# A change to a kernel

A Trainium2 kernel in raw Bass for eight cores. Each change is traced through the code before it is run; then its result is given, and at the end why.

## The inputs

From the reference program:

~~~python
D_MODEL = 1024
BATCH = 1
SEQ = 1024
DEPTH = 2
CHUNK = 64
HEAD_DIM = 64
A_HEADS = 8
A_LEFT_CHUNKS = 8
A_MAX_REL = 256
B_Q_HEADS = 8
B_KV_HEADS = 2
B_GROUP = B_Q_HEADS // B_KV_HEADS
B_WINDOW = 128
B_LEFT_CHUNKS = B_WINDOW // CHUNK - 1
ROPE_THETA = 10000.0
RMS_EPS = 1e-6
WIDTH_A = A_HEADS * HEAD_DIM
WIDTH_B = B_Q_HEADS * HEAD_DIM
KV_WIDTH_B = B_KV_HEADS * HEAD_DIM
SPLITS = (WIDTH_A, WIDTH_A, WIDTH_A, WIDTH_A, WIDTH_B, KV_WIDTH_B, KV_WIDTH_B, WIDTH_B, D_MODEL, D_MODEL)
D_IN = sum(SPLITS)
kernel_name = "hybrid_chunked_relbias_swa_sink_gated_merge"
_drawn_inputs = setup_inputs
def setup_inputs(seed: int = 0) -> dict:
    key = jax.random.key(seed)
    ks = jax.random.split(key, 10)
    x = jax.random.normal(ks[0], (BATCH, SEQ, D_MODEL), jnp.float32)
    offsets = jax.random.randint(ks[1], (BATCH,), 0, 100000, dtype=jnp.int32)
    positions = offsets[:, None] + jnp.arange(SEQ, dtype=jnp.int32)[None, :]
    norm_g = 1.0 + 0.05 * jax.random.normal(ks[2], (DEPTH, D_MODEL), jnp.float32)
    w_in = jax.random.normal(ks[3], (DEPTH, D_MODEL, D_IN), jnp.float32) * D_MODEL ** -0.5
    rel_bias = 0.5 * jax.random.normal(ks[4], (DEPTH, A_HEADS, 2 * A_MAX_REL + 1), jnp.float32)
    sinks = 0.5 * jax.random.normal(ks[5], (DEPTH, B_Q_HEADS), jnp.float32)
    w_a_out = jax.random.normal(ks[6], (DEPTH, WIDTH_A, D_MODEL), jnp.float32) * WIDTH_A ** -0.5
    w_b_out = jax.random.normal(ks[7], (DEPTH, WIDTH_B, D_MODEL), jnp.float32) * WIDTH_B ** -0.5
    w_out = jax.random.normal(ks[8], (DEPTH, D_MODEL, D_MODEL), jnp.float32) * D_MODEL ** -0.5
    final_g = 1.0 + 0.05 * jax.random.normal(ks[9], (D_MODEL,), jnp.float32)
    return {"x": x, "positions": positions, "norm_g": norm_g, "w_in": w_in,
            "rel_bias": rel_bias, "sinks": sinks, "w_a_out": w_a_out,
            "w_b_out": w_b_out, "w_out": w_out, "final_g": final_g}
def setup_inputs(seed=0):
    import zlib
    import numpy as np
    out = dict(_drawn_inputs(seed))
    spreads = {}
    factors = {'norm_g': 6.359, 'sinks': 8.0}
    for name, (base, spread) in spreads.items():
        noise = np.random.default_rng([zlib.crc32(name.encode()), seed]).standard_normal(out[name].shape)
        drawn = base * np.exp(spread * noise) if base else spread * noise
        out[name] = __import__('jax').numpy.asarray(drawn.astype(out[name].dtype))
    for name, factor in factors.items():
        out[name] = (out[name] * factor).astype(out[name].dtype)
    return out
~~~

## The kernel

This version passes the check below. Parts that the changes do not touch are left out, as marked.

~~~python
from collections import namedtuple
from contextlib import ExitStack
import concourse.bass as bass
import numpy as np
from concourse import mybir
F32 = mybir.dt.float32
F32R = mybir.dt.float32r
I32 = mybir.dt.int32
ACT = mybir.ActivationFunctionType
ALU = mybir.AluOpType
CORES = 8
P = 128
DEPTH = 2
SEQ = 1024
D = 1024
CHUNK = 64
HD = 64
HEADS = 8
LEFT = {"A": 4, "B": 1}
A_MAX_REL = 256
WIDTH = HEADS * HD
# ... lines 22 to 29 left out
KC = D // P
ST = SEQ // P
HP = HEADS // 2
COL = dict(zip(("qA", "kA", "vA", "zA", "qB", "kB", "vB", "zB", "gA", "gB"),
               np.cumsum([0, WIDTH, WIDTH, WIDTH, WIDTH, WIDTH, KVW, KVW, WIDTH, D]).tolist()))
QT = ([3, 4, 5, 6, 7], [7])
KT = ([0, 1, 2, 3, 4, 5, 6, 7], [3, 4, 5, 6, 7])
KBT = ([2, 3, 4, 5, 6, 7], [6, 7])
NQ = [len(q) * P for q in QT]
NA = 3
# ... lines 40 to 47 stand in the diff
TAB_STEPS = 17
MASK_STEPS = 13
PI2 = (6.25, 135 / 2 ** 12, 237 / 2 ** 20)
PI2 += (2 * np.pi - sum(PI2),)
Unit = namedtuple("Unit", "g i l which p u m keys")
def plan_units():
    units = []
    for l in range(DEPTH):
        i = 0
        for which in "AB":
            for p in range(HP):
                for u in (range(2) if which == "A" else [None]):
                    for m in QT[l]:
                        keys = list(range(max(0, m - LEFT[which]), m + 1))
                        units.append(Unit(len(units), i, l, which, p, u, m, keys))
# ... lines 63 to 65 left out
OF_LAYER = [[t for t in UNITS if t.l == l] for l in range(DEPTH)]
END = [OF_LAYER[l][-1].g + 1 for l in range(DEPTH)]
FIRST_B = [[t for t in OF_LAYER[l] if t.which == "B"][0].i for l in range(DEPTH)]
# ... lines 69 to 82 left out
W = {(l, *b): l * NW + i for l in range(DEPTH) for i, b in enumerate(BLOCKS[l])}
# ... lines 84 to 97 left out
for n in range(2 * NW):
    FORMER[n] = held.get(slot(n))
# ... lines 100 to 102 left out
def add_piece(l, kind, a, b, blocks, tiles):
    PN[l, kind, a, b] = len(PIECES)
    PIECES.append(Piece(len(PIECES), l, kind, a, b, [W[(l, *x)] for x in blocks], tiles))
# ... lines 106 to 123 left out
def spread(l, pieces, first, last):
    chunks = [(n, c) for n in pieces for c in range(KC * len(PIECES[n].tiles))]
    steps = last - first + 1
    for s in range(steps):
        some = chunks[len(chunks) * s // steps:len(chunks) * (s + 1) // steps]
        for n in sorted({n for n, _ in some}):
            of = [c for m, c in some if m == n]
            FILL[l].setdefault(first + s, []).append((n, of[0], of[-1] + 1))
V_FIRST = [v_pieces(0, 0, HT[0]), None]
# ... lines 133 to 142 left out
V_FIRST[1] = [n for t in HT[1] for half in range(2) for n in v_pieces(1, half, [t])]
# ... lines 144 to 162 left out
for l in range(DEPTH):
# ... lines 164 to 181 left out
def staged_at(l, s):
    return [x.n for x in PIECES if x.l == l and x.kind in STAGED and ENDS.get(x.n) == s]
def out_at(l, s):
    return [x.n for x in PIECES if x.l == l and OUT_AT.get(x.n) == s]
FIRST_USE, LAST_PIECE = {}, {}
# ... lines 187 to 189 left out
for l in range(DEPTH):
    for s in sorted(FILL[l], reverse=True):
        for n, c, _ in FILL[l][s]:
            if c == 0:
                for w in PIECES[n].blocks:
                    FIRST_USE[w] = s
SPLIT_AT = [{}, {}]
for n, s in ((6, 2), (7, 4), (8, 8), (9, 12), (10, 19), (11, 24), (12, 26), (13, 27), (14, 30), (15, 32), (16, 37), (17, 38),
             (18, 41), (19, 42), (20, 46), (21, 47), (22, 49), (23, 50), (24, 52), (25, 53), (26, 56), (27, 58), (28, 60)):
    SPLIT_AT[0].setdefault(s, []).append(n)
LATE0 = 29
# ... lines 201 to 207 stand in the diff
EARLY = 6
def release_step(n):
    return ENDS.get(LAST_PIECE.get(FORMER[n]), -9)
LOAD_AT = [{}, {}]
for n in range(EARLY, LATE0):
    s = max(release_step(n), 42 if n in (20, 21) else -9)
    LOAD_AT[0].setdefault(max(s, -1), []).append(n)
LOADS1 = W[1, "qA", 2]
for n in range(LOADS1, OUT1):
    LOAD_AT[1].setdefault(max(release_step(n), -1), []).append(n)
LOAD_AT[1][12] += range(OUT1, OUT1 + 4)
BIAS_BUFS = 3
# ... lines 220 to 225 left out
for l in range(DEPTH):
    for b in range(2 * HP):
        z = OUT_AT[PN[0, "Z", b, 1]] if l == 0 else OUT_AT[PN[1, "Z2", b // 2, 0]]
        GATE_AT[l].setdefault(max(z + 1, last_unit(l, b) + LAG_Y), []).append(b)
def build(nc, x, positions, norm_g, weights, rel_bias, sinks, final_g, rope_freq, pad, out):
    ctx = ExitStack()
    with ctx:
# ... lines 233 to 253 left out
        table = at("table", [DEPTH * HEADS, TW], F32, 136)
        ext = at("ext", [DEPTH * HEADS, EXT], F32, 141)
# ... lines 256 to 259 left out
        q1_st = at("q1_st", [P, HEADS, 2, P], F32R, 144)
# ... lines 261 to 270 left out
        bias = [at(f"bias{i}", [P, SW], F32, 188 + 2.5 * i) for i in range(BIAS_BUFS)]
# ... lines 272 to 286 left out
        corner = at("corner", [P, 2, CHUNK], F32, 195.5)
        pad_bc = at("pad_bc", [P, SEQ], F32R, 196)
        pad_f = at("pad_f", [P, SEQ], F32, 196)
        mask_b = at("mask_b", [P, 6, P], F32, 200)
# ... lines 291 to 309 left out
        ext_dram = nc.dram_tensor("ext_dram", [DEPTH * HEADS, EXT + 1], F32, kind="Internal").ap()
        bias_dram = nc.dram_tensor("bias_dram", [DEPTH * HEADS, P, SW], F32, kind="Internal").ap()
# ... lines 312 to 316 left out
        bias_in = [sem(f"bias_in{i}") for i in range(BIAS_BUFS)]
        bias_out = [sem(f"bias_out{i}") for i in range(3)]
        (table_in, rope_in, sinks_in, norm_in, pad_in, gain_in, out_s, ext_ready, ext_out, ident_s, tab, tab_act, no_sq,
         masks_set, bias_set, hi_act, hi_pool, lo_pool, lo_dve, sq_done, ms_in, ms_done, rt_done, rs_done,
         xs_done, ht_ps, ht_hi, ht_lo, pj_done, pj_hi, pj_out, rope_m, rope_o, rt_ps, vb_hi, z2_tanh, z2_out, g2_out,
         qk_done, sk_done, mx_done, ex_done, ri_done, pr_done, tr_done, ph_done, pl_done, av_done, y_half, y_mid, y_done,
         zy_done, yg_h, yg_l, g_done, sig_done, yo_done, mm_done, mt_ps, mg_h, mg_l, o_done, x_new, fin_y) = [
             sem(n) for n in (
                 "table_in rope_in sinks_in norm_in pad_in gain_in out_s ext_ready ext_out ident_s tab tab_act no_sq "
                 "masks_set bias_set hi_act hi_pool lo_pool lo_dve sq_done ms_in ms_done rt_done rs_done "
                 "xs_done ht_ps ht_hi ht_lo pj_done pj_hi pj_out rope_m rope_o rt_ps vb_hi z2_tanh z2_out g2_out "
# ... lines 328 to 334 stand in the diff
        SPLIT_ORDER += [n for n in list(range(LATE1, OUT1)) + list(range(OUT1 + 4, 2 * NW)) if n not in SPLIT_ORDER]
        NTH = {n: i for i, n in enumerate(SPLIT_ORDER)}
        def so_far(engine, n):
            return sum(engine(a) == engine(n) for a in SPLIT_ORDER[:NTH[n] + 1])
        def hi_done(n):
            return {"act": hi_act, "pool": hi_pool}[hi_engine(n)], so_far(hi_engine, n)
# ... lines 341 to 389 left out
        def head(t):
            return t.l * HEADS + 2 * t.p + t.u
# ... lines 392 to 423 left out
        BIAS_HEADS = DEPTH * HEADS
# ... lines 425 to 433 left out
        def _(sp):
            x_v = x.rearrange("(m p) c -> p m c", p=P)
            def load(n):
                if FORMER[n] is not None:
                    sp.wait_ge(*used(FORMER[n]))
                elif n >= OUT1:
                    sp.wait_ge(av_done, OF_LAYER[1][FIRST_B[1]].g)
                elif n >= NW:
                    sp.wait_ge(o_done, len(O_UNITS[0]))
                    sp.wait_ge(ht_ps, HT0[1] + 2)
                elif n >= 18:
                    sp.wait_ge(av_done, OF_LAYER[0][FIRST_B[0]].g)
                raw, _, _ = w_parts(n)
                sp.dma_start(raw, weights[n // NW, block_id(n)]).then_inc(w_in[slot(n)], 16)
            def load_x(l, t):
                sp.dma_start(x_tile(l, t), x_v[:, t, :]).then_inc((x_in, x_res)[l][t], 16)
            def load_bias(h):
                sp.wait_ge(bias_out[0 if h < BIAS_BUFS else 1 if h < HEADS else 2], 16)
                sp.dma_start(bias[h % BIAS_BUFS][:, :], bias_dram[h]).then_inc(bias_in[h % BIAS_BUFS], 16)
            def bias_rows(i, first, end):
                src = bass.AP(ext_dram.tensor, first * (EXT + 1) + P - 1, [[EXT + 1, end - first], [-1, P], [1, SW]])
                sp.dma_start(bias_dram[first:end], src).then_inc(bias_out[i], 16)
# ... lines 456 to 474 stand in the diff
            sp.wait_ge(ext_out, 16)
            bias_rows(0, 0, BIAS_BUFS)
            for n in range(4, EARLY):
# ... lines 478 to 489 stand in the diff
                            sp.wait_ge(mx_done, former.g + 1)
                            load_bias(h)
            steps(0)
            for n in range(LATE0, NW - 2):
                load(n)
                if n == LATE0 + 8:
                    sp.wait_ge(yg_l, 2 * HP)
                    sp.dma_start(norm_row[1][:, :], norm_g[1:2].to_broadcast([P, D])).then_inc(norm_in, 16)
            sp.wait_ge(yo_done, 2 * KC)
            for t in QT[0]:
                load_x(1, t)
            sp.wait_ge(mg_l, KC)
            for h in range(HEADS, HEADS + BIAS_BUFS):
                load_bias(h)
            for n in range(NW - 2, LOADS1):
                load(n)
            steps(1)
            sp.wait_ge(qk_done, END[1])
            sp.dma_start(g_row[:, :], final_g.to_broadcast([P, D])).then_inc(gain_in, 16)
            for n in range(OUT1 + 4, 2 * NW):
                load(n)
            for half in range(2):
                sp.wait_ge(fin_y, half + 1)
                cols = slice(half * D // 2, (half + 1) * D // 2)
                sp.dma_start(out[:, cols], y_fin[:, cols]).then_inc(out_s, 16)
            sp.wait_ge(out_s, 32)
        @block.gpsimd
        def _(pool):
# ... lines 518 to 523 left out
            def split_hi(n):
                if hi_engine(n) == "pool":
                    raw, hi, _ = w_parts(n)
                    pool.wait_ge(*landed(n))
                    pool.tensor_scalar(hi, raw, 1.0, 1.0, ALU.mult, ALU.mult).then_inc(hi_pool, 1)
            def split_lo(n):
                if lo_engine(n) == "pool":
                    raw, hi, lo = w_parts(n)
                    pool.wait_ge(*hi_done(n))
                    pool.tensor_tensor(lo, raw, hi.bitcast(F32), ALU.subtract).then_inc(lo_pool, 1)
            def split(n):
                split_hi(n)
                split_lo(n)
            n_masks = [0]
            def step(ins):
                n_masks[0] += 1
                ins.then_inc(masks_set, 1)
                pool.wait_ge(masks_set, n_masks[0])
            def masks():
                early = slice(0, CHUNK)
                step(pool.memset(ones[:, :].bitcast(F32), 1.0))
                step(pool.memset(corner[:, :, :], 0.0))
                step(pool.memset(corner[CHUNK:P, 0, :], -BIG))
                step(pool.memset(corner[early, 1, :], -BIG))
# ... lines 548 to 557 stand in the diff
                b = bias[h % BIAS_BUFS][:, :]
                pool.wait_ge(bias_in[h % BIAS_BUFS], 16 * (h // BIAS_BUFS + 1))
                ends = b.rearrange("p (n c) -> p n c", c=CHUNK)[:, 0:SW // CHUNK:SW // CHUNK - 1, :]
                pool.tensor_tensor(ends, ends, corner[:, :, :], ALU.add).then_inc(bias_set, 1)
            def sinks_of(t):
                former = t.g - len(s_buf[t.l])
                if t.i >= len(s_buf[t.l]):
                    pool.wait_ge(tr_done, GROUP0[former + 1])
                h = t.l * HEADS + 2 * t.p
                pool.tensor_copy(s_pair(t)[:, :, 2 * P:2 * P + 1], nsink[:, h:h + 2].unsqueeze(2)).then_inc(sk_done, 1)
            def probs(t):
                i = t.g % 8
                pool.wait_ge(ri_done, t.g + 1)
                if t.which == "A":
                    s = s_of(t)[:, 0:len(t.keys) * P]
                    pool.tensor_scalar(s, s, rinv[:, i, 0:1], 1.0, ALU.mult, ALU.mult).then_inc(pr_done, 1)
                    return
                for u in range(2):
# ... lines 576 to 587 stand in the diff
                split(n)
            def steps(l):
                units = OF_LAYER[l]
                for s in range(STEP0[l], STEPS[l]):
# ... lines 592 to 604 stand in the diff
            for h in range(HEADS, HEADS + BIAS_BUFS):
                corners(h)
            for n in range(NW + 4, BEFORE1):
                split(n)
            steps(1)
            for n in SPLIT_ORDER[NTH[LATE1 + 3] + 1:]:
                split(n)
        @block.tensor
        def _(pe):
# ... lines 614 to 617 left out
            def h_transposes(l, i):
                pe.wait_ge(xs_done, HT0[l] + i + 1)
                if i >= 2:
                    pe.wait_ge(ht_lo, HT0[l] + i - 1)
                elif l == 1:
                    pe.wait_ge(x_new, 5 + i)
                t = HT[l][i]
                src = xs7[:, :] if l == 1 and t == QT[1][0] else x_tile(l, t)
                for k in range(KC):
                    mm = pe.transpose(flat(i % 2)[:, k * P:k * P + P], src[:, k * P:k * P + P], ident[:, :])
                mm.then_inc(ht_ps, 1)
            def bank_free(n):
# ... lines 630 to 634 left out
                elif m in OUT_NO:
                    pe.wait_ge(pj_out, OUT_NO[m])
                elif m in Z2_NO:
# ... lines 638 to 640 left out
            def piece(n, first, end):
                x = PIECES[n]
                if first == 0:
                    for w in x.blocks:
                        pe.wait_ge(*split_done(w))
                    bank_free(n)
                for c in range(first, end):
                    j, k = divmod(c, KC)
                    if x.tiles[0] is None:
                        mov = k_moving(x) if x.kind == "K" else h_cols(x.b)
                        mm = mm3(bank(n)[:, 0:mov[0].shape[2]], w_one(x.blocks[0], k), [v[:, k, :] for v in mov],
                                 k == 0, k == KC - 1)
                    else:
                        t = x.tiles[j]
                        if c == 0 and x.kind == "V" and n in V_FIRST[x.l]:
                            pe.wait_ge(ht_lo, HT0[x.l] + HT[x.l].index(t) + 1)
                        mm = mm3(bank(n)[:, 256 * j:256 * j + 256], [v[:, k, :] for v in h_rows(t)],
                                 w_pair(x.blocks[0], k), k == 0, k == KC - 1)
                if end == KC * len(x.tiles):
                    mm.then_inc(pj_done, 1)
# ... lines 661 to 669 left out
            def qk(t):
                if t.g == END[0]:
                    pe.wait_ge(ht_lo, HT0[1] + len(HT[1]))
                if t.i == 0 and t.l == 0:
                    pe.wait_ge(masks_set, MASK_STEPS)
                    pe.wait_ge(ht_lo, len(HT[0]))
                if t.which == "A":
# ... lines 677 to 686 left out
                    for a, b in ((0, 384), (384, own + P)):
                        dst = scores_psum(t)[:, a:b]
                        pe.matmul(dst, q[:, 0, :], k[:, k0 + a:k0 + b], start=True, stop=False)
                        if a < own:
                            end = min(b, own)
                            pe.matmul(scores_psum(t)[:, a:end], ones[:, :], pad_bc[:, t.keys[0] * P + a:t.keys[0] * P + end],
# ... lines 693 to 740 left out
            def steps(l):
                units = OF_LAYER[l]
                for s in range(STEP0[l], STEPS[l]):
# ... lines 744 to 747 left out
                    for n, first, end in FILL[l].get(s, ()):
                        piece(n, first, end)
# ... lines 750 to 779 left out
            def out_products():
                for f, (c, tiles) in enumerate(O_UNITS[0]):
# ... lines 782 to 789 left out
                        rows = slice((t - NA) * P, (t - NA + 1) * P)
                        for k in range(KC):
                            if f == 0 and j == 0:
                                pe.wait_ge(mg_l, k + 1)
                            mm = mm3(o_psum(0, f)[:, 256 * j:256 * j + 256], [v[:, k, rows] for v in mg[0]], w_pair(n, k),
                                     k == 0, k == KC - 1)
# ... lines 796 to 803 stand in the diff
            steps(0)
            gates_and_branches()
            out_products()
            h_transposes(1, 0)
            h_transposes(1, 1)
            for i in range(len(HT[1])):
                for half in range(2):
                    piece(V_FIRST[1][2 * i + half], 0, KC)
                if i + 2 < len(HT[1]):
                    h_transposes(1, i + 2)
# ... lines 814 to 855 left out
        def _(act):
# ... lines 857 to 863 left out
            def root(i):
                l, tiles, _ = ROOTS[i]
                at_ = slice(tiles[0], tiles[-1] + 1)
                act.wait_ge(ms_done, i + 1)
                act.activation(rms[:, l, at_], ssq[:, l, at_], ACT.Sqrt).then_inc(rt_done, 1)
            def split_hi(n):
                if hi_engine(n) == "act":
                    raw, hi, _ = w_parts(n)
                    act.wait_ge(*landed(n))
                    act.activation(hi, raw, copy).then_inc(hi_act, 1)
            def h_hi(l, i):
                t, no = HT[l][i], HT0[l] + i
                act.wait_ge(ht_ps, no + 1)
                act.activation(h_rows(t)[0], flat(i % 2).rearrange("p (k s) -> p k s", k=KC), copy).then_inc(ht_hi, 1)
            def evac_hi(n):
# ... lines 879 to 883 left out
                if x.kind == "V":
                    if x.l == 0 and x.a == 1 and x.tiles[0] < NA:
                        act.wait_ge(tab_act, 2)
                    elif x.l == 0 and x.a == 1:
# ... lines 888 to 890 left out
                elif x.kind == "K":
# ... lines 892 to 896 left out
                elif x.kind == "Q":
# ... lines 898 to 904 left out
                elif x.kind == "KV":
# ... lines 906 to 911 left out
                elif x.kind == "QB":
# ... lines 913 to 918 left out
                elif x.kind == "QA":
# ... lines 920 to 940 left out
            def staged_hi(n):
# ... lines 942 to 947 left out
                elif x.kind == "Z2":
# ... lines 949 to 982 left out
            def steps(l):
                units = OF_LAYER[l]
                for s in range(STEP0[l], STEPS[l]):
                    if 0 <= s < len(units):
                        exps(units[s])
                    for n in out_at(l, s):
                        {"Z2": z2_out_of, "G2": g2_out_of}.get(PIECES[n].kind, evac_hi)(n)
# ... lines 990 to 997 left out
                        act.activation(sin_t[:, :, :].rearrange("p m c -> p (m c)"), ang[:, 0, :], ACT.Sin).then_inc(tab_act, 1)
                        act.activation(cos_t[:, :, :].rearrange("p m c -> p (m c)"), ang[:, 1, :], ACT.Sin).then_inc(tab_act, 1)
                    for n in SPLIT_AT[l].get(s, ()):
                        split_hi(n)
                    if l == 1:
                        for b in GATE_AT[1].get(s - 1, ()):
# ... lines 1004 to 1013 stand in the diff
                elif step == "root":
                    root(i)
# ... lines 1016 to 1021 stand in the diff
                    evac_hi(V_FIRST[0][i])
            act.activation(warm[:, 1:2], warm[:, 0:1], ACT.Exp)
            steps(0)
            act.wait_ge(y_done, END[0])
            for b in range(2 * HP):
                gated_hi(0, b)
# ... lines 1028 to 1030 left out
                    wait(act, mm_done, 3 * (i - 1) + (1 if br == 0 else 3))
                    act.activation(halves(gate[br][:, :]), (GA, GB)[br], ACT.Tanh, scale=0.5).then_inc(sig_done, 1)
                act.wait_ge(mm_done, 3 * i + 3)
                act.activation(mg[0][0][:, i, :], merged[i % 2][:, :], copy, scale=0.5).then_inc(mg_h, 1)
            act.activation(warm[:, 1:2], warm[:, 0:1], ACT.Sqrt)
            for f, (c, tiles) in enumerate(O_UNITS[0]):
                act.wait_ge(x_new, f + 1)
# ... lines 1038 to 1046 stand in the diff
            for step, i in v1:
                if step == "hi":
                    h_hi(1, i)
                else:
                    evac_hi(V_FIRST[1][i])
                if (step, i) == ("hi", 4):
                    act.activation(warm[:, 1:2], warm[:, 0:1], ACT.Exp)
                if step == "v" and i in (5, 7):
                    split_hi(NW + i)
# ... lines 1056 to 1060 left out
            for n in range(LATE1 + 4, OUT1):
                split_hi(n)
            merged_hi(0)
            merged_hi(1)
            for n in range(OUT1 + 4, OUT1 + 6):
                split_hi(n)
            merged_hi(2)
            merged_hi(3)
            for n in range(OUT1 + 6, 2 * NW):
                split_hi(n)
            act.activation(warm[:, 1:2], warm[:, 0:1], ACT.Sqrt)
# ... lines 1072 to 1078 stand in the diff
            a0, a1 = ang[:, 0, :], ang[:, 1, :]
            tn, tn_i = turns[:, :], turns_i[:, :]
            def angle_step(i):
                if i == 0:
                    dve.wait_ge(rope_in, 32)
                    dve.wait_ge(xs_done, len(HT[0]))
                    ins = dve.tensor_copy(pos_f[:, :], pos_i[:, :])
                elif i == 1:
                    ins = dve.tensor_tensor(a0.rearrange("p (m c) -> p m c", m=ST),
                                            pos_f[:, :].unsqueeze(2).to_broadcast([P, ST, HALF]),
                                            freq[:, :].unsqueeze(1).to_broadcast([P, ST, HALF]), ALU.mult)
                elif i == 2:
                    ins = dve.tensor_scalar(tn, a0, 1 / (2 * np.pi), None, ALU.mult)
                elif i == 3:
                    ins = dve.tensor_copy(tn_i, tn)
                elif i == 4:
                    ins = dve.tensor_copy(tn, tn_i)
                elif i < 9:
                    ins = dve.scalar_tensor_tensor(out=a0, in0=tn, scalar=-PI2[i - 5], in1=a0, op0=ALU.mult, op1=ALU.add)
                elif i == 13:
                    ins = dve.tensor_scalar(a1, a0, np.pi / 2, None, ALU.add)
                elif i == 16:
                    ins = dve.tensor_scalar(ang[:, :, :], ang[:, :, :], 3.1415925, -3.1415925, ALU.min, ALU.max)
                else:
# ... lines 1103 to 1106 left out
                    else:
                        ins = dve.tensor_tensor(a, a, wrap[:, :], ALU.add)
                ins.then_inc(tab, 1)
            def bias_rows():
                dve.wait_ge(table_in, 16)
                far = SW - CHUNK * 2 + P - 1 - A_MAX_REL
                dve.tensor_scalar(ext[:, 0:far], table[:, TW - 1:TW].to_broadcast([DEPTH * HEADS, far]),
                                  1 / SCALE, None, ALU.mult).then_inc(ext_ready, 1)
                dve.tensor_scalar(ext[:, far:EXT], table[:, TW - 1:TW - 1 - (EXT - far):-1], 1 / SCALE, None,
                                  ALU.mult).then_inc(ext_ready, 1)
            def inverse_root(i):
                l, tiles, sq = ROOTS[i]
                at_ = slice(tiles[0], tiles[-1] + 1)
                ms, y, t = ssq[:, l, at_], rstd[:, l, at_], rsq[:, l, at_]
                dve.wait_ge(sq_done, sq)
                dve.tensor_reduce(ms, part_sq[:, l, at_, :], mybir.AxisListType.X, ALU.add).then_inc(ms_in, 1)
                dve.wait_ge(ms_in, i + 1)
                dve.tensor_scalar(ms, ms, 1 / D, EPS, ALU.mult, ALU.add).then_inc(ms_done, 1)
                dve.wait_ge(rt_done, i + 1)
                for j, ins in enumerate((
                        lambda: dve.reciprocal(y, rms[:, l, at_]),
                        lambda: dve.tensor_tensor(t, y, y, ALU.mult),
                        lambda: dve.tensor_tensor(t, t, ms, ALU.mult),
                        lambda: dve.tensor_scalar(t, t, -0.5, 1.5, ALU.mult, ALU.add),
                        lambda: dve.tensor_tensor(y, y, t, ALU.mult))):
                    ins().then_inc(rs_done, 1)
                    dve.wait_ge(rs_done, 5 * i + j + 1)
            def over_rms(l, i):
                t = HT[l][i]
                dst = xs7[:, :] if l == 1 and t == QT[1][0] else x_tile(l, t)
                dve.scalar_tensor_tensor(out=dst, in0=x_tile(l, t), scalar=rstd[:, l, t:t + 1], in1=norm_row[l][:, :],
                                         op0=ALU.mult, op1=ALU.mult).then_inc(xs_done, 1)
            def h_lo(l, i):
                hi, lo = h_rows(HT[l][i])
                dve.wait_ge(ht_hi, HT0[l] + i + 1)
                dve.tensor_tensor(lo, flat(i % 2).rearrange("p (k s) -> p k s", k=KC), hi.bitcast(F32),
                                  ALU.subtract).then_inc(ht_lo, 1)
            def split_lo(n):
                if lo_engine(n) == "dve":
                    raw, hi, lo = w_parts(n)
                    dve.wait_ge(*hi_done(n))
                    dve.tensor_tensor(lo, raw, hi.bitcast(F32), ALU.subtract).then_inc(lo_dve, 1)
            def evac_lo(n):
                x, ps = PIECES[n], bank(n)
                dve.wait_ge(pj_hi, OUT_NO[n])
                if x.kind == "V":
                    v = v_tile(x.l, x.a, x.tiles[0])
                    ins = dve.tensor_tensor(v[:, :, 1:3, :], ps[:, 0:256].rearrange("p (j u c) -> p j u c", j=2, u=2),
                                            v[:, :, 0:4:3, :].bitcast(F32), ALU.subtract)
                elif x.kind == "K":
                    cols = k_cols(x)
                    for u in range(2):
                        k = k_buffer(x)[u]
                        ins = dve.tensor_tensor(k[rows_of(1 - u), cols], ps[rows_of(u), 0:cols.stop - cols.start],
                                                k[rows_of(u), cols].bitcast(F32), ALU.subtract)
                elif x.kind == "Q":
                    cols = slice(320 * x.b, 320 * x.b + 320)
                    for u in range(2):
                        q, src = q_st[0][x.a % 2][u], ps[rows_of(u), 0:320]
                        hi = q[rows_of(u), 0, cols].bitcast(F32)
                        dve.tensor_tensor(q[rows_of(u), 1, cols], src, hi, ALU.subtract)
                        ins = dve.tensor_tensor(q[rows_of(1 - u), 0, cols], src, hi, ALU.subtract)
                elif x.kind == "KV":
                    w = len(x.tiles) * P
                    cols = slice((x.tiles[0] - KBT[x.l][0]) * P, (x.tiles[0] - KBT[x.l][0]) * P + w)
                    for u in range(2):
                        src, hi = ps[rows_of(u), 0:w], kb_st[x.l][rows_of(u), u, u, cols].bitcast(F32)
                        dve.tensor_tensor(kb_st[x.l][rows_of(u), u, 1 - u, cols], src, hi, ALU.subtract)
                        ins = dve.tensor_tensor(kb_st[x.l][rows_of(1 - u), u, u, cols], src, hi, ALU.subtract)
                elif x.kind == "QB":
                    w = len(x.tiles) * P
                    c0 = (x.tiles[0] - QT[x.l][0]) * P
                    for u in range(2):
                        q = qb_st[x.l][x.a]
                        ins = dve.tensor_tensor(q[rows_of(1 - u), u:4:2, c0:c0 + w], turned(n)[rows_of(u), :, 0:w],
                                                q[rows_of(u), u:4:2, c0:c0 + w].bitcast(F32), ALU.subtract)
                elif x.kind == "QA":
                    for u in range(2):
                        h, src = slice(4 * x.a + u, 4 * x.a + 4, 2), turned(n)[rows_of(u), :, 0:P]
                        hi = q1_st[rows_of(u), h, 0, :].bitcast(F32)
                        dve.tensor_tensor(q1_st[rows_of(u), h, 1, :], src, hi, ALU.subtract)
                        ins = dve.tensor_tensor(q1_st[rows_of(1 - u), h, 0, :], src, hi, ALU.subtract)
                else:
                    z = z_act[x.a % 2][:, 320 * x.b:320 * x.b + 320]
                    ins = dve.scalar_tensor_tensor(out=z, in0=z, scalar=1.0, in1=ps[:, 0:320], op0=ALU.add, op1=ALU.mult)
                ins.then_inc(pj_out, 1)
# ... lines 1193 to 1213 left out
            def staged(n):
# ... lines 1215 to 1217 left out
                elif x.kind == "QA":
# ... lines 1219 to 1225 left out
            def maxes(t):
# ... lines 1227 to 1230 left out
                if t.which == "A":
                    w = len(t.keys) * P
                    dve.wait_ge(bias_set, head(t) + 1)
                    dve.tensor_tensor_reduce(s_of(t)[:, 0:w], scores_psum(t), bias[head(t) % BIAS_BUFS][:, SW - w:SW],
# ... lines 1235 to 1238 left out
                for u in range(2):
                    s = s_pair(t)[:, u, :]
                    ins = dve.tensor_tensor_reduce(s[:, 0:2 * P].rearrange("p (n c) -> p n c", n=2),
                                                   scores_psum(t)[:, u, :].rearrange("p (n c) -> p n c", n=2),
                                                   mask_b[:, mi:6:5 - mi, :], -SCALE, s[:, 2 * P:2 * P + 1],
# ... lines 1244 to 1250 left out
            def p_lo(t):
                for i, (first, k) in enumerate(parts_of(t)):
                    g = GROUP0[t.g] + i
                    dve.wait_ge(ph_done, g + 1)
                    if t.which == "A":
                        hi, lo = [pt[t.g % 2][:, first:first + k, part, :] for part in range(2)]
                        src = tr_bank(g)[:, 0:k * P].rearrange("p (n c) -> p n c", c=P)
                    else:
                        hi, lo = [ptb[t.g % 2][:, :, part, :, :] for part in range(2)]
                        src = tr_bank(g).rearrange("p (j u c) -> p j u c", j=2, u=2)
                    dve.tensor_tensor(lo, src, hi.bitcast(F32), ALU.subtract).then_inc(pl_done, 1)
            def y_add(t, part):
# ... lines 1263 to 1266 left out
                for u in [t.u] if t.which == "A" else range(2):
                    c0 = (0 if t.which == "A" else 256 * u) + P * part
                    y = y_place(t, u)
                    ins = dve.tensor_tensor(y, acc[rows_of(u), 4, c0:c0 + P], y, ALU.add)
# ... lines 1271 to 1280 left out
            def gated_lo(l, b):
                hi, lo = [v[:, b, :] for v in yg[l]]
                dve.wait_ge(yg_h, 2 * HP * l + b + 1)
                dve.scalar_tensor_tensor(out=lo, in0=y_block(l, b), scalar=0.5 if l == 0 else 1.0, in1=hi.bitcast(F32),
                                         op0=ALU.mult, op1=ALU.subtract).then_inc(yg_l, 1)
            def steps(l):
                units = OF_LAYER[l]
                for s in range(STEP0[l], STEPS[l]):
# ... lines 1289 to 1297 left out
                    for n in out_at(l, s):
                        if n in OUT_NO:
                            evac_lo(n)
# ... lines 1301 to 1304 left out
                    for b in GATE_AT[l].get(s, ()):
# ... lines 1306 to 1308 left out
                        angle_step(s)
                    for n in SPLIT_AT[l].get(s, ()):
                        split_lo(n)
                    if l == 1:
                        for b in GATE_AT[1].get(s - 2, ()):
                            gated_lo(1, b)
# ... lines 1315 to 1338 stand in the diff
            dve.tensor_scalar(nsink, nsink, -1.0, None, ALU.mult)
            steps(0)
            dve.wait_ge(zy_done, 2 * HP)
            for b in range(2 * HP):
                gated_lo(0, b)
            for i in range(KC):
# ... lines 1345 to 1361 left out
                        dve.wait_ge(x_res[t], 16)
                dve.wait_ge(o_done, f + 1)
                a = tiles[0] - NA
                xv = xr[:, a:a + len(tiles), 256 * c:256 * c + 256]
                dve.tensor_tensor(xv, o_psum(0, f)[:, 0:256 * len(tiles)].rearrange("p (m c) -> p m c", c=256), xv,
                                  ALU.add).then_inc(x_new, 1)
# ... lines 1368 to 1380 stand in the diff
                if i == 1:
                    over_rms(1, 4)
                for half in range(2):
                    evac_lo(V_FIRST[1][2 * i + half])
                    if (i, half) in ((2, 1), (3, 1)):
                        split_lo(NW + 2 * i + half)
                if i + 2 < len(HT[1]):
                    h_lo(1, i + 2)
            steps(1)
            def merged_lo(c):
                hi, lo = [v[:, 2 * c:2 * c + 2, :] for v in mg[1]]
                dve.wait_ge(mg_h, KC + c + 1)
                dve.scalar_tensor_tensor(out=lo, in0=merge_psum(c).rearrange("p (k s) -> p k s", k=2), scalar=0.5,
                                         in1=hi.bitcast(F32), op0=ALU.mult, op1=ALU.subtract).then_inc(mg_l, 1)
            dve.wait_ge(g2_out, len(G2))
            for c in range(4):
                cols = slice(2 * c, 2 * c + 2)
                if c < 2:
                    for n in range(LATE1 + 4 + 2 * c, LATE1 + 6 + 2 * c):
                        split_lo(n)
# ... lines 1401 to 1412 left out
            for n in range(OUT1 + 4, OUT1 + 6):
                split_lo(n)
            merged_lo(2)
            merged_lo(3)
            for n in range(OUT1 + 6, 2 * NW):
                split_lo(n)
            t = QT[1][0]
            for c in range(4):
# ... lines 1421 to 1427 stand in the diff
                dve.scalar_tensor_tensor(out=y_fin[:, cols], in0=x_tile(1, t)[:, cols], scalar=rstd[:, DEPTH, t:t + 1],
                                         in1=g_row[:, cols], op0=ALU.mult, op1=ALU.mult).then_inc(fin_y, 1)
def kernel(x, positions, norm_g, w_in, rel_bias, sinks, w_a_out, w_b_out, w_out, final_g):
    import concourse.bacc as _bacc
    from concourse.bass_utils import run_bass_kernel_spmd as _run
    def blocks(w):
        w = np.asarray(w)
        return w.reshape(DEPTH, -1, P, w.shape[2] // P, P).transpose(0, 3, 2, 1, 4)
# ... lines 1436 to 1439 left out
    shared = {"norm_g": np.ascontiguousarray(norm_g), "weights": weights,
              "rel_bias": np.ascontiguousarray(rel_bias), "sinks": np.ascontiguousarray(sinks).reshape(1, -1),
# ... lines 1442 to 1444 left out
    for c in range(CORES):
# ... lines 1446 to 1448 left out
        in_maps.append({"x": np.ascontiguousarray(x_rows[window]),
# ... lines 1450 to 1454 left out
    build(nc, ap["x"], ap["positions"], ap["norm_g"], ap["weights"], ap["rel_bias"], ap["sinks"], ap["final_g"],
# ... lines 1456 to 1458 left out
~~~

## The check

Each version is built for the chip and then run in the instruction-level simulator with its race detector on. The run must end, and the outputs must be finite and agree with the reference within bounds. A version can fail by a data race, a semaphore race, a deadlock, NaN or inf, wrong values, a read of memory that it has not written, or a refusal by the build. The simulator fills memory that was never written with NaN and refuses most reads of bytes that still belong to an earlier tile.

## Change 1, to the kernel above

~~~diff
--- before.py
+++ after.py
@@ -40,8 +40,9 @@
 NB = 5 * P
 HT = ([3, 4, 5, 6, 7, 0, 1, 2], [3, 4, 5, 6, 7])
 HT0 = (0, len(HT[0]))
-ROOTS = [(0, [3], 1), (0, [4, 5], 3), (0, [6, 7], 5), (0, [0, 1, 2], 8),
+ROOTS = [(0, [3], 1), (0, [4], 2), (0, [5], 3), (0, [6, 7], 5), (0, [0, 1, 2], 8),
          (1, [3, 4, 5], 26), (1, [6, 7], 28), (2, [7], 32)]
+ROOT1 = 5
 SW = (LEFT["A"] + 1) * P
 TW = 2 * A_MAX_REL + 1
 EXT = SW + P - 1
@@ -201,7 +202,7 @@
 LATE1 = W[1, "ab", 0]
 BEFORE1 = W[1, "kA", 1]
 for n in range(BEFORE1, LATE1):
-    SPLIT_AT[1].setdefault(FIRST_USE[n] - 1, []).append(n)
+    SPLIT_AT[1].setdefault(max(FIRST_USE[n] - 2, -2), []).append(n)
 for i in range(4):
     SPLIT_AT[1].setdefault(14 + i // 2, []).append(OUT1 + i)
     SPLIT_AT[1].setdefault(16 + i // 2, []).append(LATE1 + i)
@@ -328,7 +329,7 @@
                  "qk_done sk_done mx_done ex_done ri_done pr_done tr_done ph_done pl_done av_done y_half y_mid y_done "
                  "zy_done yg_h yg_l g_done sig_done yo_done mm_done mt_ps mg_h mg_l o_done x_new fin_y").split()]
         def hi_engine(n):
-            return "act" if n >= BEFORE1 - 4 and n % 2 else "pool"
+            return "act" if n == 1 or (n >= BEFORE1 - 4 and n % 2) else "pool"
         def lo_engine(n):
             return "dve" if n == 1 or (n >= BEFORE1 - 4 and n % 2) else "pool"
         SPLIT_ORDER = list(range(BEFORE1)) + [n for s in sorted(SPLIT_AT[1]) for n in SPLIT_AT[1][s]]
@@ -456,19 +457,19 @@
             load_x(0, HT[0][0])
             sp.dma_start(norm_row[0][:, :], norm_g[0:1].to_broadcast([P, D])).then_inc(norm_in, 16)
             load(0)
+            load(1)
             load_x(0, HT[0][1])
-            load(1)
             load_x(0, HT[0][2])
+            sp.dma_start(table[:, :], rel_bias.rearrange("l h r -> (l h) r")).then_inc(table_in, 16)
             load_x(0, HT[0][3])
-            sp.dma_start(table[:, :], rel_bias.rearrange("l h r -> (l h) r")).then_inc(table_in, 16)
+            load_x(0, HT[0][4])
+            load(2)
             sp.dma_start(nsink, sinks.to_broadcast([P, DEPTH * HEADS])).then_inc(sinks_in, 16)
-            load_x(0, HT[0][4])
             load_x(0, HT[0][5])
-            load(2)
+            load_x(0, HT[0][6])
+            load(3)
             sp.dma_start(pad_f[:, :], pad.to_broadcast([P, SEQ])).then_inc(pad_in, 16)
-            load_x(0, HT[0][6])
             load_x(0, HT[0][7])
-            load(3)
             sp.dma_start(freq[:, :], rope_freq.to_broadcast([P, HALF])).then_inc(rope_in, 16)
             with nc.allow_non_contiguous_dma(reason="a few KB"):
                 sp.dma_start(pos_i[:, :], positions.rearrange("(m p) -> p m", p=P)).then_inc(rope_in, 16)
@@ -478,12 +479,14 @@
                 load(n)
             for h in range(BIAS_BUFS):
                 load_bias(h)
-            bias_rows(1, BIAS_BUFS, HEADS)
-            bias_rows(2, HEADS, DEPTH * HEADS)
             def steps(l):
                 for s in range(STEP0[l], STEPS[l]):
                     for n in LOAD_AT[l].get(s, ()):
                         load(n)
+                    if l == 0 and s == -1:
+                        bias_rows(1, BIAS_BUFS, HEADS)
+                    if l == 0 and s == 12:
+                        bias_rows(2, HEADS, DEPTH * HEADS)
                     for h in range(l * HEADS + BIAS_BUFS, (l + 1) * HEADS):
                         former = last_of_head(h - BIAS_BUFS)
                         if former.i == s:
@@ -548,10 +551,11 @@
                 step(pool.memset(mask_b[:, 0:5, :], -BIG))
                 step(pool.memset(mask_b[:, 5, :], 0.0))
                 step(pool.memset(mask_b[early, 5, CHUNK:P], -BIG))
+            def padding():
                 pool.wait_ge(pad_in, 16)
                 step(pool.tensor_scalar(pad_bc[:, :], pad_f[:, :], 1.0, 1.0, ALU.mult, ALU.mult))
                 for i, m in enumerate(QT[0]):
-                    step(pool.tensor_scalar(mask_b[early, i, CHUNK:P], pad_bc[early, m * P - CHUNK:m * P].bitcast(F32),
+                    step(pool.tensor_scalar(mask_b[0:CHUNK, i, CHUNK:P], pad_bc[0:CHUNK, m * P - CHUNK:m * P].bitcast(F32),
                                             1.0, 1.0, ALU.mult, ALU.mult))
                 assert n_masks[0] == MASK_STEPS
             def corners(h):
@@ -576,12 +580,11 @@
                     s = s_pair(t)[:, u, 0:2 * P]
                     ins = pool.tensor_scalar(s, s, rinv[:, i, u:u + 1], 1.0, ALU.mult, ALU.mult)
                 ins.then_inc(pr_done, 1)
-            split_hi(0)
-            split_hi(1)
-            split_lo(0)
+            masks()
+            split(0)
             split(2)
-            masks()
             split(3)
+            padding()
             for h in range(BIAS_BUFS):
                 corners(h)
             for n in range(4, EARLY):
@@ -592,13 +595,17 @@
                     for t in units[FIRST_B[l]:]:
                         if t.i == s + 1:
                             sinks_of(t)
+                    if l == 1:
+                        for n in SPLIT_AT[l].get(s, ()):
+                            split(n)
                     if 0 <= s < len(units):
                         probs(units[s])
                     for h in range(l * HEADS + BIAS_BUFS, (l + 1) * HEADS):
                         if first_of_head(h).i == s + (2, 1)[l]:
                             corners(h)
-                    for n in SPLIT_AT[l].get(s, ()):
-                        split(n)
+                    if l == 0:
+                        for n in SPLIT_AT[l].get(s, ()):
+                            split(n)
             steps(0)
             for n in range(LATE0, NW + 4):
                 split(n)
@@ -796,8 +803,10 @@
                     mm.then_inc(o_done, 1)
             pe.wait_ge(ident_s, 2)
             h_transposes(0, 0)
+            piece(V_FIRST[0][0], 0, KC)
             h_transposes(0, 1)
-            for i in range(len(HT[0])):
+            h_transposes(0, 2)
+            for i in range(1, len(HT[0])):
                 piece(V_FIRST[0][i], 0, KC)
                 if i + 2 < len(HT[0]):
                     h_transposes(0, i + 2)
@@ -1004,10 +1013,10 @@
                             gated_hi(1, b)
             act.wait_ge(no_sq, 1)
             act.activation(warm[:, 1:2], warm[:, 0:1], ACT.Sqrt)
-            for step, i in (("sq", 0), ("root", 0), ("sq", 1), ("sq", 2), ("root", 1), ("ext", 0), ("hi", 0), ("sq", 3),
-                            ("hi", 1), ("sq", 4), ("root", 2), ("v", 0), ("hi", 2), ("sq", 5), ("v", 1), ("sq", 6),
-                            ("hi", 3), ("sq", 7), ("root", 3), ("v", 2), ("hi", 4), ("v", 3), ("hi", 5), ("v", 4),
-                            ("hi", 6), ("v", 5), ("hi", 7), ("v", 6), ("v", 7)):
+            for step, i in (("sq", 0), ("root", 0), ("w", 1), ("hi", 0), ("sq", 1), ("root", 1), ("sq", 2), ("root", 2),
+                            ("ext", 0), ("hi", 1), ("v", 0), ("sq", 3), ("sq", 4), ("root", 3), ("hi", 2), ("sq", 5),
+                            ("v", 1), ("sq", 6), ("hi", 3), ("sq", 7), ("root", 4), ("v", 2), ("hi", 4), ("v", 3),
+                            ("hi", 5), ("v", 4), ("hi", 6), ("v", 5), ("hi", 7), ("v", 6), ("v", 7)):
                 if step == "sq":
                     act.wait_ge(x_in[HT[0][i]], 16)
                     squares(0, HT[0][i], 0, D, 0)
@@ -1016,6 +1025,8 @@
                 elif step == "ext":
                     act.wait_ge(ext_ready, 2)
                     act.dma_start(ext_dram[:, 0:EXT], ext[:, :]).then_inc(ext_out, 16)
+                elif step == "w":
+                    split_hi(i)
                 elif step == "hi":
                     h_hi(0, i)
                 else:
@@ -1038,9 +1049,9 @@
                 for t in tiles:
                     squares(1, t, 256 * c, 256, c)
                 if f == 6:
-                    root(4)
+                    root(ROOT1)
             h_hi(1, 0)
-            root(5)
+            root(ROOT1 + 1)
             v1 = [("hi", 1)]
             for i in range(len(HT[1])):
                 v1 += [("v", 2 * i), ("v", 2 * i + 1)] + ([("hi", i + 2)] if i + 2 < len(HT[1]) else [])
@@ -1072,7 +1083,7 @@
             for c in range(4):
                 act.wait_ge(x_new, len(O_UNITS[0]) + c + 1)
                 squares(2, QT[1][0], 256 * c, 256, c)
-            root(6)
+            root(ROOT1 + 2)
         @block.vector
         def _(dve):
             n_steps = [0]
@@ -1315,24 +1326,22 @@
             inverse_root(0)
             dve.wait_ge(norm_in, 16)
             over_rms(0, 0)
-            inverse_root(1)
-            over_rms(0, 1)
+            split_lo(1)
+            h_lo(0, 0)
+            for i in (1, 2):
+                inverse_root(i)
+                over_rms(0, i)
             bias_rows()
-            h_lo(0, 0)
-            split_lo(1)
-            over_rms(0, 2)
             h_lo(0, 1)
-            inverse_root(2)
             evac_lo(V_FIRST[0][0])
+            inverse_root(3)
             over_rms(0, 3)
             for i in range(2, len(HT[0])):
                 h_lo(0, i)
-                if i == 2:
-                    over_rms(0, 4)
+                evac_lo(V_FIRST[0][i - 1])
                 if i == 3:
-                    inverse_root(3)
-                evac_lo(V_FIRST[0][i - 1])
-                if i + 2 < len(HT[0]) and i > 2:
+                    inverse_root(4)
+                if i + 2 < len(HT[0]):
                     over_rms(0, i + 2)
             evac_lo(V_FIRST[0][-1])
             dve.wait_ge(sinks_in, 16)
@@ -1368,13 +1377,13 @@
             for f in range(7):
                 residual(f)
             dve.wait_ge(norm_in, 32)
-            inverse_root(4)
+            inverse_root(ROOT1)
             over_rms(1, 0)
             residual(7)
             over_rms(1, 1)
             over_rms(1, 2)
             h_lo(1, 0)
-            inverse_root(5)
+            inverse_root(ROOT1 + 1)
             over_rms(1, 3)
             h_lo(1, 1)
             for i in range(len(HT[1])):
@@ -1421,7 +1430,7 @@
                 dve.wait_ge(o_done, len(O_UNITS[0]) + c + 1)
                 xv = x_tile(1, t)[:, 256 * c:256 * c + 256]
                 dve.tensor_tensor(xv, o_psum(1, c)[:, 0:256], xv, ALU.add).then_inc(x_new, 1)
-            inverse_root(6)
+            inverse_root(ROOT1 + 2)
             dve.wait_ge(gain_in, 16)
             for half in range(2):
                 cols = slice(half * D // 2, (half + 1) * D // 2)
~~~

### Trace

1. Diff, hunk by hunk.
 - ROOTS: layer 0 goes from four groups to five. Tiles 4 and 5 become separate with sq counts 2 and 3. ROOT1 = 5.
 - SPLIT_AT[1]: one step earlier, clamped at -2.
 - hi_engine: block 1 goes from pool to act.
 - sp prologue: loads reordered. bias_rows(1) and (2) move into steps(0), at s = -1 and s = 12.
 - pool: masks() is split into masks() and padding(), the prologue is reordered, and layer 1 splits precede probs.
 - PE prologue: V piece 0 comes before transposes 1 and 2.
 - act prologue: new list of steps, with "w". Later root indices use ROOT1.
 - DVE prologue: new order of inverse_root, over_rms, h_lo, evac_lo. Later indices use ROOT1.

2. ROOTS counts. HT[0] = 3,4,5,6,7,0,1,2. Squares 0, 1, 2 cover tiles 3, 4, 5, giving sq_done 1, 2, 3. Squares 3 and 4 cover tiles 6 and 7, giving 5. Squares 5 to 7 give 8. These agree with the new list. Layer 1 roots are indices 5 and 6, and the final one is 7, matching ROOT1, ROOT1+1 and ROOT1+2. `dve.wait_ge(rs_done, 5 * i + j + 1)` scales with i and stays consistent.

3. Block 1 on act. `hi_done(1)` gives hi_act with so_far = 1. Act runs ("w", 1) as its first split, so its value is 1. Pool's order 0, 2, 3 is SPLIT_ORDER without 1, so hi_pool runs 1, 2, 3. DVE's `split_lo(1)` waits hi_act >= 1. Act is a legal engine for this SBUF-to-SBUF copy, already used for odd blocks. The split is consistent.

4. masks() and padding(). Steps in masks: ones, three on corner, three on mask_b = 7. padding adds 1 + 5 = 6, total 13 = MASK_STEPS. `early` is replaced by `0:CHUNK` in padding, so no name is missing. corner is at 195.5, mask_b at 200, pad at 196; they do not overlap the bias slots at 188 to 195.5. corners(h) still follows both on pool.

5. bias_rows placement. Could load_bias(3) wait on bias_out[1] before its DMA is issued? Head 0 has units 0 to 4, so that load is at s = 4, after s = -1. LOAD_AT[0] already uses -1 as a live step. Heads 8 and up are loaded after steps(0), beyond s = 12. Order holds.

6. SPLIT_AT[1] at -2 needs STEP0[1] <= -2. STEP0, FORMER and the fill ranges are left out, so this stays open and carries no weight.

7. PE prologue now: t0, p0, t1, t2, p1, t3, p2, t4, p3 and so on. t2 waits ht_lo >= 1, which p0 has already required. p1 waits ht_lo >= 2, and t3 also waits 2. No later PE item is needed by an earlier one.

8. DVE prologue, in order: ir0, over0, split_lo(1), h_lo0, ir1, over1, ir2, over2, bias_rows, h_lo1, evac_lo V0, ir3, over3. Then the loop:
 - i = 2: h_lo2, evac_lo V1, over4.
 - i = 3: h_lo3, evac_lo V2, ir4, over5.
 - i = 4: h_lo4, evac_lo V3, over6.
 Act, in order: sq0, root0, w1, hi0, sq1, root1, sq2, root2, ext, hi1, v0, sq3, sq4, root3, hi2, sq5, v1, sq6, hi3, sq7, root4, v2, hi4.

9. First trips of the pair.
 - root0 needs ms_done 1, from ir0 after sq_done 1. Then t0 needs xs_done 1, and hi0 follows.
 - split_lo(1) and h_lo0 are met by w1 and hi0. ir1 needs sq_done 2 and ir2 needs 3, both supplied before ext.
 - ext needs ext_ready 2, from bias_rows after over2. hi1 needs t1, which follows p0; blocks 0 and 1 are split by then.
 - evac_lo V0 needs act v0. ir3 needs sq_done 5 (sq3, sq4), and root3 needs ms_done 4. These all advance.

10. Middle trip. hi2 needs t2, with xs_done 3 present. DVE does h_lo2; PE runs p1; act runs sq5 and v1; DVE evacuates V1 and runs over4. PE t3 has xs_done 4 and ht_lo 2, so act's hi3 completes, and DVE's h_lo3 completes too. Act then does sq7 and reaches root4.

11. Does root4 get its input? `act.wait_ge(ms_done, i + 1)` with i = 4 asks for 5. ms_done is incremented once per inverse_root, so the fifth comes from inverse_root(4). In the new loop at i = 3, the line `evac_lo(V_FIRST[0][i - 1])` stands ahead of `inverse_root(4)`. That call is for V piece 2 and begins `dve.wait_ge(pj_hi, OUT_NO[n])`, the third evacuation. Act's third evacuation, ("v", 2), is listed directly after ("root", 4).

12. Could the count be met otherwise? The OUT_NO table is left out, but PE uses `pe.wait_ge(pj_out, OUT_NO[m])` for a freed bank, so the number counts that piece itself. Act's evac_hi supplies the high half that evac_lo subtracts. With v0 and v1 done, pj_hi is 2, and 3 is needed. Act issues its queue in order (the Trainium skill's PSUM page calls the ScalarE and VectorE queues strict FIFO), and a wait blocks what is behind it. DVE is held at pj_hi >= 3, act at ms_done >= 5, and each releasing instruction is behind the other's wait. The removed text had `inverse_root(3)` ahead of that evac_lo, in step with act's root before v2; the new order drops this.

13. Knock-on: PE runs p2 and t4, then p3 needs ht_lo 4 (present) and t5 needs xs_done 6, which DVE never supplies. Nothing else breaks the cycle.

14. Ranking: the act/DVE cycle around root 4 and V piece 2 occurs in the prologue on every schedule, before any layer 1 split or attention step. Block 1's move, the masks and the bias rows close. The forecast is a deadlock.

Verdict before the run: it deadlocks (chance of passing: 3 in 100).

### Result

The version deadlocked.

~~~text
DeadlockException: Deadlock detected!
simulate(): machine quiescent with 41 timeline(s) still parked — deadlock:
  core 0 I-1255: parked on SemWait { wait: SyncWait { sync_type: semaphore, id: 158, ant_name: Some("xs_done"), wait_mode: sem_ge_imm, wait_value: Some(6), wait_reg: None }, receive_overhead_ns: 12 }
  core 0 I-173: parked on SemWait { wait: SyncWait { sync_type: semaphore, id: 162, ant_name: Some("pj_done"), wait_mode: sem_ge_imm, wait_value: Some(8), wait_reg: None }, receive_overhead_ns: 0 }
  core 0 I-507: parked on SemWait { wait: SyncWait { sync_type: semaphore, id: 128, ant_name: Some("bias_in0"), wait_mode: sem_ge_imm, wait_value: Some(16), wait_reg: None }, receive_overhead_ns: 35 }
[cut]
~~~

## Trying a fix

Steps 11 to 13 found it. The wait on xs_done for 6 fits step 13's sixth transpose, short of over_rms(0, 5). DVE must run inverse_root(4) before evac_lo of V piece 2, since act has ("root", 4) before ("v", 2). The other two printed waits are likely knock-on.

~~~diff
--- before.py
+++ after.py
@@ -1339,7 +1339,7 @@
             for i in range(2, len(HT[0])):
                 h_lo(0, i)
-                evac_lo(V_FIRST[0][i - 1])
                 if i == 3:
                     inverse_root(4)
+                evac_lo(V_FIRST[0][i - 1])
                 if i + 2 < len(HT[0]):
                     over_rms(0, i + 2)
~~~

inverse_root(4) waits for sq_done 8, which act's ("sq", 7) gives ahead of ("root", 4), and then both engines reach V piece 2. The swap changes no count. What the deadlock may have hidden is layer 1: splits one step earlier and ahead of probs on pool, where a load could wait for a piece that needs those probs, and the clamp at -2 against a STEP0 that is left out. That risk is modest. Chance of passing: 83 in 100.

The patched version passed the check.

The run confirms that swapping the two calls in the `i == 3` trip ends the deadlock; the patched version was not run on a chip. The patch cures the fault and keeps every hunk of the change. The lines of the message that are printed show neither the wait on `ms_done` nor the one on `pj_hi`; the cycle is read from the code, and the repair's pass bears it out. The tie of the `pj_done` and `bias_in0` waits to this cycle was a guess. No hunk was tested alone.

## Why change 1 failed

The rule that decides the case is in the code: a wait holds everything behind it in its engine's queue, and the Trainium skill's PSUM page states strict FIFO for ScalarE and VectorE. Before the change, `inverse_root(3)` stood ahead of the same `evac_lo`, matching `("root", 3)` before `("v", 2)` on act. A chip would hang too (not run).

The trace in hindsight. The forecast of a deadlock was right, and steps 11 and 12 decided it. Step 6 was left open because `STEP0` is not printed; the patched version keeps the earlier layer 1 splits and passes, which settles that doubt for the simulator. Step 5 rested on step -1 being live, and the same run bears that out. Step 12 inferred the meaning of `OUT_NO` from PE's use of it; the table is left out, but the repair's effect supports the reading. No second fault was named, and none showed.

To carry over. When prologue steps on two in-order engines are reordered, write both lists side by side and look for a pair of handshakes in opposite directions, here `ms_done` and `pj_hi`, where each engine waits for the other's signal ahead of giving its own. One engine that signals before it waits is enough to break such a pair. In a loop, check this trip by trip.
